# A change to a kernel

A Trainium2 kernel in Tile for eight cores. Each change is traced through the code before it is run; then its result is given, and at the end why.

## The inputs

From the reference program:

~~~python
D_MODEL = 1024
BATCH = 1
SEQ = 1024
DEPTH = 1
N_META = 16
DA_HEADS = 8
DA_HEAD_DIM = 64
DA_VDIM = 2 * DA_HEAD_DIM
DA_WIDTH = DA_HEADS * DA_VDIM
RET_HEADS = 4
RET_QK_DIM = D_MODEL // RET_HEADS
RET_V_DIM = 2 * D_MODEL // RET_HEADS
RET_WIDTH = RET_HEADS * RET_V_DIM
RET_CHUNK = 128
Q_BLOCK = 128
D_FF = 4 * D_MODEL
NORM_EPS = 1e-6
SPLITS = (
    DA_HEADS * 2 * DA_HEAD_DIM,
    DA_HEADS * 2 * DA_HEAD_DIM,
    DA_WIDTH,
    RET_HEADS * RET_QK_DIM,
    RET_HEADS * RET_QK_DIM,
    RET_WIDTH,
    RET_WIDTH,
    D_MODEL,
    D_MODEL,
)
D_IN = sum(SPLITS)
SPLIT_POINTS = tuple(int(c) for c in np.cumsum(SPLITS)[:-1])
kernel_name = "hybrid_diffattn_retention_gated_block"
_drawn_inputs = setup_float32
def setup_float32(seed: int = 0) -> dict:
    key = jax.random.key(0)
    ks = jax.random.split(key, 20)
    f = jnp.float32
    nrm = lambda k, shape, s: jax.random.normal(k, shape, f) * s
    return {
        "x": nrm(ks[0], (BATCH, SEQ, D_MODEL), 1.0),
        "meta_tokens": nrm(ks[1], (N_META, D_MODEL), 1.0),
        "norm_mix_g": 1.0 + nrm(ks[2], (DEPTH, D_MODEL), 0.02),
        "w_in": nrm(ks[3], (DEPTH, D_MODEL, D_IN), D_MODEL ** -0.5),
        "da_lambda_q1": nrm(ks[4], (DEPTH, DA_HEAD_DIM), 0.1),
        "da_lambda_k1": nrm(ks[5], (DEPTH, DA_HEAD_DIM), 0.1),
        "da_lambda_q2": nrm(ks[6], (DEPTH, DA_HEAD_DIM), 0.1),
        "da_lambda_k2": nrm(ks[7], (DEPTH, DA_HEAD_DIM), 0.1),
        "da_head_g": 1.0 + nrm(ks[8], (DEPTH, DA_VDIM), 0.02),
        "w_proj_da": nrm(ks[9], (DEPTH, DA_WIDTH, D_MODEL), DA_WIDTH ** -0.5),
        "w_proj_ret": nrm(ks[10], (DEPTH, RET_WIDTH, D_MODEL), RET_WIDTH ** -0.5),
        "w_out": nrm(ks[11], (DEPTH, D_MODEL, D_MODEL), D_MODEL ** -0.5),
        "norm_mlp_g": 1.0 + nrm(ks[12], (DEPTH, D_MODEL), 0.02),
        "w_up": nrm(ks[13], (DEPTH, D_MODEL, D_FF), D_MODEL ** -0.5),
        "w_down": nrm(ks[14], (DEPTH, D_FF, D_MODEL), D_FF ** -0.5),
        "final_norm_g": 1.0 + nrm(ks[15], (D_MODEL,), 0.02),
    }
def setup_float32(seed=0):
    import zlib
    import numpy as np
    out = dict(_drawn_inputs(seed))
    spreads = {}
    factors = {'norm_mix_g': 2.803,
     'da_lambda_k1': 4.238,
     'da_lambda_q2': 4.444,
     'da_head_g': 6.464,
     'norm_mlp_g': 3.403,
     'final_norm_g': 2.849}
    for name, (base, spread) in spreads.items():
        noise = np.random.default_rng([zlib.crc32(name.encode()), seed]).standard_normal(out[name].shape)
        drawn = base * np.exp(spread * noise) if base else spread * noise
        out[name] = __import__('jax').numpy.asarray(drawn.astype(out[name].dtype))
    for name, factor in factors.items():
        out[name] = (out[name] * factor).astype(out[name].dtype)
    return out
def setup_inputs():
    return {k: jnp.asarray(v).astype(jnp.bfloat16) for k, v in setup_float32(0).items()}
~~~

## The kernel

This version passes the check below.

~~~python
import numpy as np
import ml_dtypes
import concourse.bass as bass
from concourse import mybir
F32 = mybir.dt.float32
BF16 = mybir.dt.bfloat16
ACTF = mybir.ActivationFunctionType
ALU = mybir.AluOpType
AX = mybir.AxisListType
EPS = 1e-6
KB = 1024
P = 128
def input_shard_spec():
    return {}
def _tables():
    ident = np.eye(P, dtype=np.float32)
    q = np.arange(P)[:, None]
    k = np.arange(P)[None, :]
    maskneg = np.where(k <= q, 0.0, -1e30).astype(np.float32)
    mask01 = np.where(k >= q, 1.0, 0.0).astype(np.float32)
    ones = np.ones((P, P), np.float32)
    cmat = np.concatenate([ident, maskneg, mask01, ones], axis=1).astype(ml_dtypes.bfloat16)
    lg = np.log(1.0 - 2.0 ** (-5.0 - np.arange(4, dtype=np.float64)))
    core = np.zeros((8, P, 2), np.float32)
    alib = np.zeros((8, 2, 1040), np.float32)
    kpos = np.concatenate([np.arange(16, 1040), np.arange(16)])
    for c in range(8):
        core[c, :, 0] = lg[c // 2]
        core[c, :, 1] = -lg[c // 2]
        slope = 2.0 ** (-(c + 1.0))
        alib[c, 0] = slope * (kpos // 16) * 16
        alib[c, 1] = slope * (kpos % 16)
    return cmat, core, alib.astype(ml_dtypes.bfloat16)
def kernel(tc, ins, outs):
    nc = tc.nc
    out = outs[0]
    groups = [list(range(8))]
    cmat_np, core_np, alib_np = _tables()
    cmat_d = nc.inline_tensor(cmat_np, name="cmat")
    core_d = nc.inline_tensor(core_np, name="corec")
    alib_d = nc.inline_tensor(alib_np, name="alibc")
    x = ins["x"][0]
    w_in = ins["w_in"][0].rearrange("(ko p) c -> p ko c", p=P)
    with (
        tc.sbuf_pool(name="big", bufs=1) as big,
        tc.sbuf_pool(name="mid", bufs=1) as mid,
        tc.sbuf_pool(name="sb", bufs=1) as sb,
        tc.sbuf_pool(name="st", bufs=4) as st,
        tc.psum_pool(name="pmm", bufs=2) as pmm,
        tc.psum_pool(name="psc", bufs=2) as psc,
        tc.psum_pool(name="ptr", bufs=1) as ptr,
        tc.psum_pool(name="psm", bufs=1) as psm,
        tc.manual_schedule(engines={mybir.EngineType.SP, mybir.EngineType.PE, mybir.EngineType.Activation, mybir.EngineType.DVE}),
    ):
        def bt(name, shape, off_kb, dt=BF16):
            return big.tile(shape, dt, name=name, tag=name, offset=int(off_kb * KB))
        def mt(name, shape, off_b, dt=BF16):
            return mid.tile(shape, dt, name=name, tag=name, offset=off_b)
        pid = nc.sync.partition_id()
        xt = [bt(f"xt{rb}", [P, 1024], 16 + 2 * rb) for rb in range(9)]
        def load_x(rb):
            if rb < 8:
                nc.sync.dma_start(out=xt[rb][:], in_=x[rb * P:(rb + 1) * P, :])
            else:
                nc.sync.dma_start(out=xt[rb][:16], in_=ins["meta_tokens"][:, :])
        cm = sb.tile([P, 4 * P], BF16, name="cm")
        nc.sync.dma_start(out=cm[:], in_=cmat_d[:, :])
        ident, maskneg, mask01, ones = (cm[:, i * P:(i + 1) * P] for i in range(4))
        gmix = sb.tile([P, 8], BF16, name="gmix")
        load_x(0)
        nc.sync.dma_start(out=gmix[:], in_=ins["norm_mix_g"][0].rearrange("(ko p) -> p ko", p=P))
        wv = bt("wv", [P, 8, 384], 80)
        wqa = bt("wqa", [P, 8, 128], 86)
        wka = bt("wka", [P, 8, 128], 88)
        wqr = bt("wqr", [P, 8, 256], 90)
        wkr = bt("wkr", [P, 8, 256], 94)
        wgr = bt("wgr", [P, 8, 256], 98)
        pidx = pid
        nc.sync.dma_start(out=wv[:, :, 0:128], in_=w_in[:, :, bass.ds(pidx * 128 + 2048, 128)])
        nc.sync.dma_start(out=wv[:, :, 128:384], in_=w_in[:, :, bass.ds(pidx * 256 + 5120, 256)])
        for rb in range(1, 4):
            load_x(rb)
        nc.sync.dma_start(out=wqa[:], in_=w_in[:, :, bass.ds(pidx * 128, 128)])
        nc.sync.dma_start(out=wka[:], in_=w_in[:, :, bass.ds(pidx * 128 + 1024, 128)])
        load_x(8)
        for rb in range(4, 8):
            load_x(rb)
        cc = sb.tile([P, 2], F32, name="cc")
        nc.sync.dma_start(out=cc[:], in_=core_d[bass.ds(pidx, 1), :, :].rearrange("o p c -> (o p) c"))
        uT = [bt("uT0", [P, 8, 512], 102), bt("uT1", [P, 8, 512], 110)]
        uTm = bt("uTm", [P, 8, 16], 118)
        qa = [bt(f"qa{c}", [66, 1024], 118.5 + 2 * c) for c in range(2)]
        ka = [bt(f"ka{c}", [66, 1040], 122.5 + 2.5 * c) for c in range(2)]
        qr = bt("qr", [P, 2, 1024], 128)
        kr = bt("kr", [P, 2, 1040], 132)
        v = [bt(f"v{i}", [P, 384], 136.25 + 0.75 * i) for i in range(9)]
        for c in range(2):
            nc.sync.dma_start(out=ka[c][64:66, :], in_=alib_d[bass.ds(pidx, 1), :, :].rearrange("o a k -> (o a) k"))
            nc.gpsimd.memset(qa[c][64:66, :], 1.0)
        lmt = sb.tile([P, 4, 64], BF16, name="lmt")
        for i, n in enumerate(("da_lambda_q1", "da_lambda_k1", "da_lambda_q2", "da_lambda_k2")):
            nc.sync.dma_start(out=lmt[:, i, :], in_=ins[n][0:1, :].broadcast_to([P, 64]))
        hg = sb.tile([P, 1], BF16, name="hg")
        nc.sync.dma_start(out=hg[:], in_=ins["da_head_g"][0].rearrange("(p o) -> p o", o=1))
        nc.sync.dma_start(out=wqr[:], in_=w_in[:, :, bass.ds((pidx >> 1) * 256 + 3072, 256)])
        nc.sync.dma_start(out=wkr[:], in_=w_in[:, :, bass.ds((pidx >> 1) * 256 + 4096, 256)])
        nc.sync.dma_start(out=wgr[:], in_=w_in[:, :, bass.ds(pidx * 256 + 7168, 256)])
        pos = mt("pos", [P, 1040], 0, F32)
        nc.gpsimd.iota(pos[:, 0:1024], [[1, 1024]], base=0, channel_multiplier=0, allow_small_or_imprecise_dtypes=True)
        nc.gpsimd.iota(pos[:, 1024:1040], [[1, 16]], base=-16, channel_multiplier=0, allow_small_or_imprecise_dtypes=True)
        half = sb.tile([P, 8], F32, name="half")
        nc.vector.memset(half[:], -0.5)
        def rsqrt(dst, src, n, w):
            nc.gpsimd.tensor_tensor(dst, src, half[:n, 0:w], ALU.pow)
        op = {}
        xs = {}
        def norm(key, xin, n, tile):
            junk = sb.tile([P, 1024], BF16, name="junk", tag="junk", bufs=1)
            ss = st.tile([P, 1], F32, name="ss")
            nc.scalar.activation(junk[:n], xin[:n], ACTF.Square, scale=1.0 / 32.0, accum_out=ss[:n])
            rs = st.tile([P, 1], F32, name="rs")
            nc.gpsimd.tensor_scalar(ss[:n], ss[:n], EPS, None, ALU.add)
            rsqrt(rs[:n], ss[:n], n, 1)
            nc.vector.tensor_scalar(tile[:n], xin[:n], rs[:n], None, ALU.mult)
            xs[key] = tile
        def flip(key, n, dst, pool, tag):
            pt = pool.tile([P, 8, P], BF16, name="ptp", tag=tag)
            for ko in range(8):
                nc.tensor.transpose(pt[:, ko, :n], xs[key][:n, ko * P:(ko + 1) * P], ident[:n, :n])
            nc.vector.tensor_tensor(dst, pt[:, :, :n], gmix[:, :, None].broadcast_to([P, 8, n]), ALU.mult)
        def ucol(rb):
            return (lambda ko: uTm[:, ko, :]) if rb == 8 else (lambda ko: uT[rb // 4][:, ko, (rb % 4) * P:(rb % 4 + 1) * P])
        def vproj(rb):
            n = 16 if rb == 8 else P
            u = ucol(rb)
            ps = pmm.tile([P, 512], F32, name="ps", tag="mm")
            for ko in range(8):
                nc.tensor.matmul(ps[:n, 0:384], u(ko), wv[:, ko, :], start=ko == 0, stop=ko == 7)
            nc.scalar.activation(v[rb][:n], ps[:n, 0:384], ACTF.Copy)
        def qk_da(w, dst, sc, c):
            ps = pmm.tile([P, 512], F32, name="ps", tag="mm")
            for ko in range(8):
                nc.tensor.matmul(ps[:], w[:, ko, :], uT[c][:, ko, :], start=ko == 0, stop=ko == 7)
            for j in range(2):
                nc.scalar.activation(dst[j][0:64, c * 512:(c + 1) * 512], ps[64 * j:64 * j + 64, :], ACTF.Copy, scale=sc)
        def k_meta():
            ps = pmm.tile([P, 512], F32, name="ps", tag="mm")
            for ko in range(8):
                nc.tensor.matmul(ps[:, 0:16], wka[:, ko, :], uTm[:, ko, :], start=ko == 0, stop=ko == 7)
            for j in range(2):
                nc.scalar.activation(ka[j][0:64, 1024:1040], ps[64 * j:64 * j + 64, 0:16], ACTF.Copy)
        for rb in range(8):
            op[f"A{rb}"] = lambda rb=rb: norm(rb, xt[rb], P, bt(f"xs{rb % 2}", [P, 1024], 43 + 2 * (rb % 2)))
            op[f"B{rb}"] = lambda rb=rb: flip(rb, P, uT[rb // 4][:, :, (rb % 4) * P:(rb % 4 + 1) * P], *((psc, "sc") if rb < 4 else (ptr, "tr")))
        op["A8"] = lambda: norm(8, xt[8], 16, sb.tile([P, 1024], BF16, name="xs", tag="xs"))
        op["B8"] = lambda: flip(8, 16, uTm[:], ptr, "tr")
        for rb in range(9):
            op[f"V{rb}"] = lambda rb=rb: vproj(rb)
        for c in range(2):
            op[f"Q{c}"] = lambda c=c: qk_da(wqa, qa, 0.125, c)
            op[f"K{c}"] = lambda c=c: qk_da(wka, ka, 1.0, c)
        op["Km"] = k_meta
        tabs = {}
        def decay():
            tq = bt("tq", [P, 1024], 34, F32)
            tk = bt("tk", [P, 1040], 38, F32)
            nc.scalar.activation(tq[:], pos[:, 0:1024], ACTF.Exp, scale=cc[:, 0:1])
            nc.scalar.activation(tk[:], pos[:], ACTF.Exp, scale=cc[:, 1:2])
            tabs["q"], tabs["k"] = tq, tk
        op["T"] = decay
        wgt = [bt("wga", [P, 8, 1024], 48), bt("wgb", [P, 8, 1024], 64)]
        for g in range(2):
            nc.sync.dma_start(out=wgt[g][:], in_=w_in[:, :, 9216 + g * 1024:10240 + g * 1024])
        xo = sb.tile([P, 1024], BF16, name="xo")
        nc.sync.dma_start(out=xo[:], in_=x[bass.ds(pid * P, P), :])
        wpa = bt("wpa", [P, 8, 1024], 0)
        nc.sync.dma_start(out=wpa[:], in_=ins["w_proj_da"][0].rearrange("(ko p) c -> p ko c", p=P))
        wpr = [bt(f"wpr{g}", [P, 8, 1024], 16 + 16 * g) for g in range(2)]
        def load_wpr(g):
            nc.sync.dma_start(out=wpr[g][:], in_=ins["w_proj_ret"][0].rearrange("(ko p) c -> p ko c", p=P)[:, 8 * g:8 * g + 8, :])
        load_wpr(0)
        gmlp = sb.tile([P, 8], BF16, name="gmlp")
        nc.sync.dma_start(out=gmlp[:], in_=ins["norm_mlp_g"][0].rearrange("(ko p) -> p ko", p=P))
        fgb = sb.tile([P, 1024], BF16, name="fgb")
        nc.sync.dma_start(out=fgb[:], in_=ins["final_norm_g"].rearrange("(o c) -> o c", o=1).broadcast_to([P, 1024]))
        lpr = sb.tile([P, 2, 64], F32, name="lpr")
        nc.vector.tensor_tensor(lpr[:], lmt[:, 0:4:2, :], lmt[:, 1:4:2, :], ALU.mult)
        lsum = sb.tile([P, 2], F32, name="lsum")
        nc.vector.tensor_reduce(lsum[:], lpr[:], AX.X, ALU.add)
        lex = sb.tile([P, 2], F32, name="lex")
        nc.scalar.activation(lex[:], lsum[:], ACTF.Exp)
        nlam = sb.tile([P, 1], F32, name="nlam")
        nc.vector.scalar_tensor_tensor(nlam[:], lex[:, 1:2], -0.2, lex[:, 0:1], ALU.add, ALU.subtract)
        gs = sb.tile([P, 1], F32, name="gs")
        nc.vector.tensor_scalar(gs[:], hg[:], 0.8, None, ALU.mult)
        send_a = sb.tile([P, 8, P], BF16, name="send_a")
        recv_a = sb.tile([P, 8, P], BF16, name="recv_a")
        at = {}
        def scores(i):
            n = 128 * (i + 1)
            w = n + 16
            e = [mt(f"e{c}{i % 2}", [P, 1040], 2080 * (2 * c + i % 2)) for c in range(2)]
            s2 = st.tile([P, 2], F32, name="s2")
            for c in range(2):
                sc = psc.tile([P, 1024], F32, name="sc", tag="sc")
                q = qa[c][:, i * P:(i + 1) * P]
                hi = min(w, 1024)
                for a in range(0, hi, 512):
                    b = min(a + 512, n)
                    last = n <= a + 512
                    if b > a:
                        nc.tensor.matmul(sc[:, a:b], q, ka[c][:, a:b], start=True, stop=not last)
                    if last and a < n:
                        nc.tensor.matmul(sc[:, n - P:n], ident, maskneg, start=False, stop=True)
                    if n < 1024 and a <= n < a + 512:
                        nc.tensor.matmul(sc[:, n:w], q, ka[c][:, 1024:1040], start=True, stop=True)
                nm = st.tile([P, 2], F32, name="nm")
                nc.vector.tensor_reduce(nm[:, 0:1], sc[:, 0:hi], AX.X, ALU.max, negate=True)
                if n == 1024:
                    sm = psm.tile([P, 16], F32, name="sm", tag="sm")
                    nc.tensor.matmul(sm[:], q, ka[c][:, 1024:1040], start=True, stop=True)
                    nc.vector.tensor_reduce(nm[:, 1:2], sm[:], AX.X, ALU.max, negate=True)
                    nc.vector.tensor_tensor(nm[:, 0:1], nm[:, 0:1], nm[:, 1:2], ALU.min)
                    sp = st.tile([P, 2], F32, name="sp")
                    nc.scalar.activation(e[c][:, 0:1024], sc[:], ACTF.Exp, bias=nm[:, 0:1], accum_out=sp[:, 0:1])
                    nc.scalar.activation(e[c][:, 1024:1040], sm[:], ACTF.Exp, bias=nm[:, 0:1], accum_out=sp[:, 1:2])
                    nc.vector.tensor_tensor(s2[:, c:c + 1], sp[:, 0:1], sp[:, 1:2], ALU.add)
                else:
                    nc.scalar.activation(e[c][:, 0:w], sc[:, 0:w], ACTF.Exp, bias=nm[:, 0:1], accum_out=s2[:, c:c + 1])
            at[i] = [e, s2]
        def combine(i):
            e, s2 = at[i]
            w = 128 * (i + 1) + 16
            r2 = st.tile([P, 2], F32, name="r2")
            nc.vector.reciprocal(r2[:], s2[:])
            cf = st.tile([P, 1], F32, name="cf")
            nc.vector.scalar_tensor_tensor(cf[:], s2[:, 0:1], nlam[:], r2[:, 1:2], ALU.mult, ALU.mult)
            nc.vector.scalar_tensor_tensor(e[0][:, 0:w], e[1][:, 0:w], cf[:], e[0][:, 0:w], ALU.mult, ALU.add)
            at[i] = [e, r2]
        def a_flip(i):
            e, r2 = at[i]
            n = 128 * (i + 1)
            pt = ptr.tile([P, 8, P], BF16, name="pt", tag="tr")
            for j in range(i + 1):
                nc.tensor.transpose(pt[:, j, :], e[0][:, j * P:(j + 1) * P], ident)
            aT = mt(f"aT{i % 2}", [P, 9, P], 8320 + 2304 * (i % 2))
            nc.scalar.activation(aT[:, 0:i + 1, :], pt[:, 0:i + 1, :], ACTF.Copy)
            pm = psm.tile([16, P], BF16, name="pm", tag="sm")
            nc.tensor.transpose(pm[:], e[0][:, n:n + 16], ident)
            nc.vector.tensor_copy(aT[0:16, 8, :], pm[:])
            at[i] = [aT, r2]
        def a_out(i):
            aT, r2 = at[i]
            po = psm.tile([P, P], F32, name="po", tag="sm")
            for j in range(i + 1):
                nc.tensor.matmul(po[:], aT[:, j, :], v[j][:, 0:P], start=j == 0, stop=False)
            nc.tensor.matmul(po[:], aT[0:16, 8, :], v[8][0:16, 0:P], start=False, stop=True)
            jk = sb.tile([P, P], BF16, name="jk", tag="jk", bufs=2)
            so = st.tile([P, 1], F32, name="so")
            nc.scalar.activation(jk[:], po[:], ACTF.Square, scale=r2[:, 0:1], accum_out=so[:])
            ro = st.tile([P, 2], F32, name="ro")
            nc.gpsimd.tensor_scalar(ro[:, 0:1], so[:], 1.0 / 128.0, EPS, ALU.mult, ALU.add)
            rsqrt(ro[:, 1:2], ro[:, 0:1], P, 1)
            yb = sb.tile([P, P], BF16, name="yb", tag="yb", bufs=2)
            nc.vector.tensor_scalar(yb[:], po[:], ro[:, 1:2], r2[:, 0:1], ALU.mult, ALU.mult)
            at[i] = yb
        def a_send(i):
            py = psm.tile([P, P], BF16, name="py", tag="sm")
            nc.tensor.transpose(py[:], at[i][:], ident)
            nc.scalar.activation(send_a[:, i, :], py[:], ACTF.Copy, scale=gs[:])
        for i in range(8):
            for t, f in zip("smtoy", (scores, combine, a_flip, a_out, a_send)):
                op[f"{t}{i}"] = lambda i=i, f=f: f(i)
        sg = sb.tile([P, 2, 1024], BF16, name="sg", tag="sg")
        def ret_proj(w, dst, tab, c, d):
            ps = pmm.tile([P, 512], F32, name="ps", tag="mm")
            for ko in range(8):
                nc.tensor.matmul(ps[:], w[:, ko, d * P:(d + 1) * P], uT[c][:, ko, :], start=ko == 0, stop=ko == 7)
            nc.vector.tensor_tensor(dst[:, d, c * 512:(c + 1) * 512], ps[:], tabs[tab][:, c * 512:(c + 1) * 512], ALU.mult)
        def kr_meta():
            for d in range(2):
                ps = pmm.tile([P, 512], F32, name="ps", tag="mm")
                for ko in range(8):
                    nc.tensor.matmul(ps[:, 0:16], wkr[:, ko, d * P:(d + 1) * P], uTm[:, ko, :], start=ko == 0, stop=ko == 7)
                nc.vector.tensor_tensor(kr[:, d, 1024:1040], ps[:, 0:16], tabs["k"][:, 1024:1040], ALU.mult)
        def gr_proj(c, d):
            ps = pmm.tile([P, 512], F32, name="ps", tag="mm")
            for ko in range(8):
                nc.tensor.matmul(ps[:], wgr[:, ko, d * P:(d + 1) * P], uT[c][:, ko, :], start=ko == 0, stop=ko == 7)
            th = sb.tile([P, 512], F32, name="th", tag="th", bufs=2)
            nc.scalar.activation(th[:], ps[:], ACTF.Tanh, scale=0.5)
            nc.vector.scalar_tensor_tensor(sg[:, d, c * 512:(c + 1) * 512], th[:], 1.0, ps[:], ALU.add, ALU.mult)
        for c in range(2):
            for d in range(2):
                op[f"q{c}{d}"] = lambda c=c, d=d: ret_proj(wqr, qr, "q", c, d)
                op[f"k{c}{d}"] = lambda c=c, d=d: ret_proj(wkr, kr, "k", c, d)
                op[f"g{c}{d}"] = lambda c=c, d=d: gr_proj(c, d)
        op["km"] = kr_meta
        wup_d = ins["w_up"][0].rearrange("(ko p) c -> p ko c", p=P)
        wup = {}
        def load_up(g):
            wup[g] = bt(f"up{g}", [P, 8, 1024], 80 + 16 * g)
            nc.sync.dma_start(out=wup[g][:], in_=wup_d[:, :, g * 1024:(g + 1) * 1024])
        def a2a(send, recv):
            with tc.collective(replica_groups=groups, shared_outs=[recv[:]], sems=1) as cx:
                inc = cx.remote_dma_broadcast_einops(recv[:], send[:], remote_sem=cx.sems[0], rearrange="R P S F -> S P R F")
                cx.wait_inc(cx.sems[0], inc, acquire=[recv[:]])
        op["L"] = lambda: (load_wpr(1), load_up(0), load_up(1), load_up(2))
        op["CA"] = lambda: a2a(send_a, recv_a)
        send_r = sb.tile([P, 8, 258], BF16, name="send_r", tag="send_r")
        recv_r = sb.tile([P, 8, 258], BF16, name="recv_r")
        rt = {}
        units = [(c, kb) for c in range(2) for kb in [8] + list(range(4 * c + 4))]
        def ret_s(u):
            c, kb = units[u]
            if kb == 8:
                rt["o", c] = psc.tile([P, 2, 512], F32, name="po2", tag="sc")
            kp = 16 if kb == 8 else P
            c0 = 0 if kb == 8 else max(0, kb * P - c * 512)
            ps = pmm.tile([P, 512], F32, name="ps", tag="mm")
            for d in range(2):
                nc.tensor.matmul(ps[:kp, c0:512], kr[:, d, kb * P:kb * P + kp], qr[:, d, c * 512 + c0:(c + 1) * 512], start=d == 0, stop=d == 1)
            pT = mt(f"pT{u % 4}", [P, 512], 12928 + 1024 * (u % 4))
            f0 = c0
            if kb != 8 and kb >= 4 * c:
                nc.vector.scalar_tensor_tensor(pT[:, c0:c0 + P], ps[:, c0:c0 + P], 1.0 / 16.0, mask01, ALU.mult, ALU.mult)
                f0 = c0 + P
            if f0 < 512:
                if f0 == 0 and u % 2:
                    nc.vector.tensor_scalar(pT[:kp, f0:512], ps[:kp, f0:512], 1.0 / 16.0, None, ALU.mult)
                else:
                    nc.scalar.activation(pT[:kp, f0:512], ps[:kp, f0:512], ACTF.Copy, scale=1.0 / 16.0)
            rt[u] = pT, kp, c0
        def ret_o(u):
            c, kb = units[u]
            pT, kp, c0 = rt[u]
            for e_ in range(2):
                nc.tensor.matmul(rt["o", c][:, e_, c0:512], v[kb][:kp, P + e_ * P:2 * P + e_ * P], pT[:kp, c0:512], start=kb == 8, stop=kb == 4 * c + 3)
        def ret_y(c):
            po2 = rt["o", c]
            osq = sb.tile([P, 2, 512], BF16, name="osq", tag="mT")
            for a in range(2):
                b = 1 - a
                nc.scalar.activation(osq[:, a, :], po2[:, a, :], ACTF.Square)
                nc.vector.tensor_tensor(
                    send_r[:, 4 * c:4 * c + 4, b * P:(b + 1) * P],
                    po2[:, b, :].rearrange("p (s r) -> p s r", s=4),
                    sg[:, b, c * 512:(c + 1) * 512].rearrange("p (s r) -> p s r", s=4), ALU.mult)
            rt["q", c] = osq
        def ret_z(c):
            osq = rt["q", c]
            ps2 = psm.tile([P, 4], F32, name="ps2", tag="sm")
            for j in range(4):
                for e_ in range(2):
                    nc.tensor.matmul(ps2[:, j:j + 1], osq[:, e_, j * P:(j + 1) * P], ones[:, 0:1], start=e_ == 0, stop=e_ == 1)
            nc.vector.tensor_copy(send_r[:, 4 * c:4 * c + 4, 256], ps2[:, 0:4])
            nc.vector.tensor_tensor(send_r[:, 4 * c:4 * c + 4, 257], ps2[:, 0:4], send_r[:, 4 * c:4 * c + 4, 256], ALU.subtract)
        for u in range(len(units)):
            op[f"r{u}"] = lambda u=u: ret_s(u)
            op[f"w{u}"] = lambda u=u: ret_o(u)
        for c in range(2):
            op[f"Y{c}"] = lambda c=c: ret_y(c)
            op[f"Z{c}"] = lambda c=c: ret_z(c)
        op["CR"] = lambda: a2a(send_r, recv_r)
        uo = sb.tile([P, 8, P], BF16, name="uo", tag="uo")
        tg = {}
        def gate(g):
            tg[g] = mt(f"tg{g}", [P, 8, P], 8320 + 2304 * g)
            pg = psc.tile([P, 8, P], F32, name="pg", tag="sc")
            for cb in range(8):
                for ko in range(8):
                    nc.tensor.matmul(pg[:, cb, :], wgt[g][:, ko, cb * P:(cb + 1) * P], uo[:, ko, :], start=ko == 0, stop=ko == 7)
                if cb % 4 == 3:
                    hs = slice(cb - 3, cb + 1)
                    nc.scalar.activation(tg[g][:, hs, :], pg[:, hs, :], ACTF.Tanh, scale=0.5)
        op["XA"] = lambda: norm("o", xo, P, sb.tile([P, 1024], BF16, name="xs", tag="xs"))
        op["XB"] = lambda: flip("o", P, uo[:], ptr, "tr")
        op["G0"] = lambda: gate(0)
        op["G1"] = lambda: gate(1)
        plan = """
            A0 A1 B0 A2 B1 V0 A3 B2 V1 A8 B3 V2 A4 V3 T Q0 B8 K0 V8 Km
            A5 B4 s0 V4 A6 B5 m0 V5 t0 s1 A7 B6 o0 V6 m1 t1 y0 B7 s2 o1 V7 m2 t2 y1 s3 o2
            Q1 m3 t3 y2 K1 o3 s4 y3
            q00 m4 q01 t4 s5 k00 o4 k01 m5 y4 t5 s6 q10 o5 q11 km m6 y5 t6 s7 k10 o6 k11 m7 y6 t7 L
            g00 o7 g01 XA y7 CA g10 XB g11
            r0 r1 w0 r2 w1 r3 w2 r4 w3 r5 w4 Y0 r6 w5 r7 Z0 w6 r8 w7 r9 w8 r10 w9 r11 w10 r12 w11 r13 w12 w13 Y1
            G0 Z1 CR G1
        """
        for t in plan.split():
            op[t]()
        wo = bt("wo", [P, 8, 1024], 48)
        nc.sync.dma_start(out=wo[:], in_=ins["w_out"][0].rearrange("(ko p) c -> p ko c", p=P))
        load_up(3)
        wdn_d = ins["w_down"][0].rearrange("(ko p) c -> p ko c", p=P)
        wdn = [bt(f"dn{g}", [P, 8, 1024], o) for g, o in enumerate((64, 0, 16, 32))]
        for g in range(4):
            nc.sync.dma_start(out=wdn[g][:], in_=wdn_d[:, 8 * g:8 * g + 8, :])
        rr = st.tile([P, 8], F32, name="rr")
        nc.vector.tensor_reduce(rr[:, 0:4], recv_r[:, :, 256:258].rearrange("p (h s) c -> p h s c", s=2), AX.XY, ALU.add)
        nc.vector.tensor_scalar(rr[:, 0:4], rr[:, 0:4], 4.0 / 512.0, 4.0 * EPS, ALU.mult, ALU.add)
        rsqrt(rr[:, 4:8], rr[:, 0:4], P, 4)
        dg = sb.tile([P, 4, P], BF16, name="dg")
        for h in range(4):
            nc.vector.tensor_scalar(dg[:, h, :], ident, rr[:, 4 + h:5 + h], None, ALU.mult)
        prb = pmm.tile([P, 4, P], F32, name="prb", tag="mm")
        yr = sb.tile([P, 8, 2, P], BF16, name="yr", tag="sg")
        g1 = mt("g1", [P, 8, P], 12928, F32)
        pa = psc.tile([P, 8, P], F32, name="pa", tag="sc")
        for cb in range(8):
            for h in range(8):
                nc.tensor.matmul(pa[:, cb, :], wpa[:, h, cb * P:(cb + 1) * P], recv_a[:, h, :], start=h == 0, stop=h == 7)
            if cb == 3:
                nc.tensor.matmul(prb[:].rearrange("p a b -> p (a b)"), ones, dg[:].rearrange("p a b -> p (a b)"), start=True, stop=True)
                for h in range(4):
                    nc.vector.tensor_tensor(
                        yr[:, 2 * h:2 * h + 2, :, :].rearrange("p s e r -> p (s e) r"),
                        recv_r[:, 2 * h:2 * h + 2, 0:256].rearrange("p s (e r) -> p s e r", e=2),
                        prb[:, h, None, None, :].broadcast_to([P, 2, 2, P]), ALU.mult)
        for h in range(2):
            nc.vector.scalar_tensor_tensor(g1[:, 4 * h:4 * h + 4, :], tg[0][:, 4 * h:4 * h + 4, :], 1.0, pa[:, 4 * h:4 * h + 4, :], ALU.add, ALU.mult)
        mT = sb.tile([P, 8, P], BF16, name="mT", tag="mT")
        pr = psc.tile([P, 8, P], F32, name="pr", tag="sc")
        for cb in range(8):
            for k in range(16):
                nc.tensor.matmul(pr[:, cb, :], wpr[k // 8][:, k % 8, cb * P:(cb + 1) * P], yr[:, k // 2, k % 2, :], start=k == 0, stop=k == 15)
            if cb % 4 == 3:
                hs = slice(cb - 3, cb + 1)
                g2 = sb.tile([P, 4, P], F32, name="g2", tag="th", bufs=2)
                nc.vector.scalar_tensor_tensor(g2[:], tg[1][:, hs, :], 1.0, pr[:, hs, :], ALU.add, ALU.mult)
                nc.vector.tensor_tensor(mT[:, hs, :], g1[:, hs, :], g2[:], ALU.add)
        h2 = sb.tile([P, 1024], F32, name="h2", tag="send_r")
        hb = sb.tile([P, 1024], BF16, name="hb", tag="xs")
        u2 = sb.tile([P, 8, P], BF16, name="u2", tag="uo")
        hT = mt("hT", [P, 32, P], 0)
        ph = psc.tile([P, 2, 512], F32, name="ph", tag="sc")
        for kk in range(2):
            for n in range(2):
                cs = slice(n * 512, (n + 1) * 512)
                for k in range(4 * kk, 4 * kk + 4):
                    nc.tensor.matmul(ph[:, n, :], mT[:, k, :], wo[:, k, cs], start=k == 0, stop=k == 7)
                if kk:
                    nc.vector.scalar_tensor_tensor(hb[:, cs], ph[:, n, :], 0.5, xo[:, cs], ALU.mult, ALU.add)
        pu = [pmm.tile([P, 512], F32, name="ps", tag="mm") for _ in range(2)]
        def up(f, ps, kos):
            for j in range(4):
                fb = 4 * f + j
                for ko in kos:
                    nc.tensor.matmul(ps[:, j * P:(j + 1) * P], wup[fb // 8][:, ko, (fb % 8) * P:(fb % 8 + 1) * P], u2[:, ko, :], start=ko == 0 and j == 0, stop=ko == 7 and j == 3)
        def relu2(f, ps):
            rl = sb.tile([P, 512], F32, name="rl", tag="th", bufs=2)
            nc.scalar.activation(rl[:], ps[:], ACTF.Relu)
            nc.vector.tensor_tensor(hT[:, 4 * f:4 * f + 4, :].rearrange("p a r -> p (a r)"), rl[:], rl[:], ALU.mult)
        for n in range(2):
            pt = ptr.tile([P, 4, P], BF16, name="pt", tag="tr") if n == 0 else psm.tile([P, 4, P], BF16, name="pt1", tag="sm")
            hs = slice(4 * n, 4 * n + 4)
            if n:
                for f in range(2):
                    up(f, pu[f], range(4))
            for k in range(4):
                nc.tensor.transpose(pt[:, k, :], hb[:, (4 * n + k) * P:(4 * n + k + 1) * P], ident)
            nc.vector.tensor_tensor(u2[:, hs, :], pt[:], gmlp[:, hs, None].broadcast_to([P, 4, P]), ALU.mult)
        for n in range(2):
            cs = slice(n * 512, (n + 1) * 512)
            nc.vector.scalar_tensor_tensor(h2[:, cs], ph[:, n, :], 0.5, xo[:, cs], ALU.mult, ALU.add)
        for f in range(8):
            if f < 2:
                up(f, pu[f], range(4, 8))
                relu2(f, pu[f])
            else:
                ps = pmm.tile([P, 512], F32, name="ps", tag="mm")
                up(f, ps, range(8))
                relu2(f, ps)
        junk = sb.tile([P, 1024], BF16, name="junk", tag="junk", bufs=1)
        ss = st.tile([P, 1], F32, name="ss")
        nc.scalar.activation(junk[:], h2[:], ACTF.Square, scale=1.0 / 32.0, accum_out=ss[:])
        rs2 = sb.tile([P, 1], F32, name="rs2")
        nc.vector.tensor_scalar(rs2[:], ss[:], EPS, None, ALU.add)
        nc.vector.reciprocal(rs2[:], rs2[:])
        pd = psc.tile([P, 2, 512], F32, name="pd", tag="sc")
        y = sb.tile([P, 1024], F32, name="y", tag="sg")
        yf = sb.tile([P, 1024], F32, name="yf", tag="th2")
        ob = sb.tile([P, 1024], BF16, name="ob", tag="xs")
        s3 = st.tile([P, 2], F32, name="s3")
        for n in range(2):
            cs = slice(n * 512, (n + 1) * 512)
            for fb in range(32):
                nc.tensor.matmul(pd[:, n, :], hT[:, fb, :], wdn[fb // 8][:, fb % 8, cs], start=fb == 0, stop=fb == 31)
            nc.vector.scalar_tensor_tensor(y[:, cs], pd[:, n, :], rs2[:], h2[:, cs], ALU.mult, ALU.add)
            junk = sb.tile([P, 1024], BF16, name="junk", tag="junk", bufs=1)
            nc.scalar.activation(junk[:, cs], y[:, cs], ACTF.Square, scale=1.0 / 32.0, accum_out=s3[:, n:n + 1])
            nc.vector.tensor_tensor(yf[:, cs], y[:, cs], fgb[:, cs], ALU.mult)
        r3 = st.tile([P, 2], F32, name="r3")
        nc.gpsimd.tensor_tensor(r3[:, 0:1], s3[:, 0:1], s3[:, 1:2], ALU.add)
        nc.gpsimd.tensor_scalar(r3[:, 0:1], r3[:, 0:1], EPS, None, ALU.add)
        rsqrt(r3[:, 1:2], r3[:, 0:1], P, 1)
        nc.vector.tensor_scalar(ob[:, 0:640], yf[:, 0:640], r3[:, 1:2], None, ALU.mult)
        nc.scalar.activation(ob[:, 640:1024], yf[:, 640:1024], ACTF.Copy, scale=r3[:, 1:2])
        every = bt("every", [P, 8, 1024], 80)
        with tc.collective(replica_groups=groups, shared_outs=[every[:]], sems=1) as c3:
            inc = c3.remote_dma_broadcast_einops(every[:], ob[:], remote_sem=c3.sems[0], repeat="R P F -> S P R F")
            c3.wait_inc(c3.sems[0], inc, acquire=[every[:]])
        nc.sync.dma_start(out=out[0].rearrange("(r p) f -> p r f", p=P), in_=every[:])
~~~

## The check

Each version is built for the chip and then run in the instruction-level simulator with its race detector on. The run must end, and the outputs must be finite and agree with the reference within bounds. A version can fail by a data race, a semaphore race, a deadlock, NaN or inf, wrong values, a read of memory that it has not written, or a refusal by the build. The simulator fills memory that was never written with NaN and refuses most reads of bytes that still belong to an earlier tile. Tile gives a tile its slot at its first write; tiles of one tag take their slots in the order in which the code first writes them, while other ready work may be reordered; a deadlock over slots is found when the kernel is built.

## Change 1, to the kernel above

~~~diff
--- before.py
+++ after.py
@@ -68,6 +68,7 @@
         ident, maskneg, mask01, ones = (cm[:, i * P:(i + 1) * P] for i in range(4))
         gmix = sb.tile([P, 8], BF16, name="gmix")
         load_x(0)
+        load_x(1)
         nc.sync.dma_start(out=gmix[:], in_=ins["norm_mix_g"][0].rearrange("(ko p) -> p ko", p=P))
         wv = bt("wv", [P, 8, 384], 80)
         wqa = bt("wqa", [P, 8, 128], 86)
@@ -78,12 +79,12 @@
         pidx = pid
         nc.sync.dma_start(out=wv[:, :, 0:128], in_=w_in[:, :, bass.ds(pidx * 128 + 2048, 128)])
         nc.sync.dma_start(out=wv[:, :, 128:384], in_=w_in[:, :, bass.ds(pidx * 256 + 5120, 256)])
-        for rb in range(1, 4):
+        for rb in range(2, 6):
             load_x(rb)
         nc.sync.dma_start(out=wqa[:], in_=w_in[:, :, bass.ds(pidx * 128, 128)])
         nc.sync.dma_start(out=wka[:], in_=w_in[:, :, bass.ds(pidx * 128 + 1024, 128)])
         load_x(8)
-        for rb in range(4, 8):
+        for rb in range(6, 8):
             load_x(rb)
         cc = sb.tile([P, 2], F32, name="cc")
         nc.sync.dma_start(out=cc[:], in_=core_d[bass.ds(pidx, 1), :, :].rearrange("o p c -> (o p) c"))
@@ -114,15 +115,19 @@
             nc.gpsimd.tensor_tensor(dst, src, half[:n, 0:w], ALU.pow)
         op = {}
         xs = {}
-        def norm(key, xin, n, tile):
+        def rstd(dst, src, n, w):
+            nc.gpsimd.tensor_scalar(dst, src, EPS, None, ALU.add)
+            rsqrt(dst, dst, n, w)
+        def norm_sq(key, n):
             junk = sb.tile([P, 1024], BF16, name="junk", tag="junk", bufs=1)
             ss = st.tile([P, 1], F32, name="ss")
-            nc.scalar.activation(junk[:n], xin[:n], ACTF.Square, scale=1.0 / 32.0, accum_out=ss[:n])
+            nc.scalar.activation(junk[:n], xs[key][:n], ACTF.Square, scale=1.0 / 32.0, accum_out=ss[:n])
             rs = st.tile([P, 1], F32, name="rs")
-            nc.gpsimd.tensor_scalar(ss[:n], ss[:n], EPS, None, ALU.add)
-            rsqrt(rs[:n], ss[:n], n, 1)
-            nc.vector.tensor_scalar(tile[:n], xin[:n], rs[:n], None, ALU.mult)
-            xs[key] = tile
+            rstd(rs[:n], ss[:n], n, 1)
+            xs["r", key] = rs
+        def norm_mul(key, n, dst):
+            nc.vector.tensor_scalar(dst[:n], xs[key][:n], xs["r", key][:n], None, ALU.mult)
+            xs[key] = dst
         def flip(key, n, dst, pool, tag):
             pt = pool.tile([P, 8, P], BF16, name="ptp", tag=tag)
             for ko in range(8):
@@ -150,9 +155,13 @@
             for j in range(2):
                 nc.scalar.activation(ka[j][0:64, 1024:1040], ps[64 * j:64 * j + 64, 0:16], ACTF.Copy)
         for rb in range(8):
-            op[f"A{rb}"] = lambda rb=rb: norm(rb, xt[rb], P, bt(f"xs{rb % 2}", [P, 1024], 43 + 2 * (rb % 2)))
-            op[f"B{rb}"] = lambda rb=rb: flip(rb, P, uT[rb // 4][:, :, (rb % 4) * P:(rb % 4 + 1) * P], *((psc, "sc") if rb < 4 else (ptr, "tr")))
-        op["A8"] = lambda: norm(8, xt[8], 16, sb.tile([P, 1024], BF16, name="xs", tag="xs"))
+            xs[rb] = xt[rb]
+            op[f"A{rb}"] = lambda rb=rb: norm_sq(rb, P)
+            op[f"N{rb}"] = lambda rb=rb: norm_mul(rb, P, xt[rb])
+            op[f"B{rb}"] = lambda rb=rb: flip(rb, P, uT[rb // 4][:, :, (rb % 4) * P:(rb % 4 + 1) * P], psc, "sc")
+        xs[8] = xt[8]
+        op["A8"] = lambda: norm_sq(8, 16)
+        op["N8"] = lambda: norm_mul(8, 16, xt[8])
         op["B8"] = lambda: flip(8, 16, uTm[:], ptr, "tr")
         for rb in range(9):
             op[f"V{rb}"] = lambda rb=rb: vproj(rb)
@@ -183,16 +192,18 @@
         nc.sync.dma_start(out=gmlp[:], in_=ins["norm_mlp_g"][0].rearrange("(ko p) -> p ko", p=P))
         fgb = sb.tile([P, 1024], BF16, name="fgb")
         nc.sync.dma_start(out=fgb[:], in_=ins["final_norm_g"].rearrange("(o c) -> o c", o=1).broadcast_to([P, 1024]))
-        lpr = sb.tile([P, 2, 64], F32, name="lpr")
-        nc.vector.tensor_tensor(lpr[:], lmt[:, 0:4:2, :], lmt[:, 1:4:2, :], ALU.mult)
-        lsum = sb.tile([P, 2], F32, name="lsum")
-        nc.vector.tensor_reduce(lsum[:], lpr[:], AX.X, ALU.add)
-        lex = sb.tile([P, 2], F32, name="lex")
-        nc.scalar.activation(lex[:], lsum[:], ACTF.Exp)
         nlam = sb.tile([P, 1], F32, name="nlam")
-        nc.vector.scalar_tensor_tensor(nlam[:], lex[:, 1:2], -0.2, lex[:, 0:1], ALU.add, ALU.subtract)
         gs = sb.tile([P, 1], F32, name="gs")
-        nc.vector.tensor_scalar(gs[:], hg[:], 0.8, None, ALU.mult)
+        def lam_op():
+            lpr = sb.tile([P, 2, 64], F32, name="lpr")
+            nc.vector.tensor_tensor(lpr[:], lmt[:, 0:4:2, :], lmt[:, 1:4:2, :], ALU.mult)
+            lsum = sb.tile([P, 2], F32, name="lsum")
+            nc.vector.tensor_reduce(lsum[:], lpr[:], AX.X, ALU.add)
+            lex = sb.tile([P, 2], F32, name="lex")
+            nc.scalar.activation(lex[:], lsum[:], ACTF.Exp)
+            nc.vector.scalar_tensor_tensor(nlam[:], lex[:, 1:2], -0.2, lex[:, 0:1], ALU.add, ALU.subtract)
+            nc.vector.tensor_scalar(gs[:], hg[:], 0.8, None, ALU.mult)
+        op["LM"] = lam_op
         send_a = sb.tile([P, 8, P], BF16, name="send_a")
         recv_a = sb.tile([P, 8, P], BF16, name="recv_a")
         at = {}
@@ -231,8 +242,9 @@
         def combine(i):
             e, s2 = at[i]
             w = 128 * (i + 1) + 16
-            r2 = st.tile([P, 2], F32, name="r2")
-            nc.vector.reciprocal(r2[:], s2[:])
+            r2 = st.tile([P, 3], F32, name="r2")
+            nc.vector.reciprocal(r2[:, 0:2], s2[:])
+            nc.vector.tensor_scalar(r2[:, 2:3], r2[:, 0:1], 128.0 ** -0.5, None, ALU.mult)
             cf = st.tile([P, 1], F32, name="cf")
             nc.vector.scalar_tensor_tensor(cf[:], s2[:, 0:1], nlam[:], r2[:, 1:2], ALU.mult, ALU.mult)
             nc.vector.scalar_tensor_tensor(e[0][:, 0:w], e[1][:, 0:w], cf[:], e[0][:, 0:w], ALU.mult, ALU.add)
@@ -257,10 +269,9 @@
             nc.tensor.matmul(po[:], aT[0:16, 8, :], v[8][0:16, 0:P], start=False, stop=True)
             jk = sb.tile([P, P], BF16, name="jk", tag="jk", bufs=2)
             so = st.tile([P, 1], F32, name="so")
-            nc.scalar.activation(jk[:], po[:], ACTF.Square, scale=r2[:, 0:1], accum_out=so[:])
+            nc.scalar.activation(jk[:], po[:], ACTF.Square, scale=r2[:, 2:3], accum_out=so[:])
             ro = st.tile([P, 2], F32, name="ro")
-            nc.gpsimd.tensor_scalar(ro[:, 0:1], so[:], 1.0 / 128.0, EPS, ALU.mult, ALU.add)
-            rsqrt(ro[:, 1:2], ro[:, 0:1], P, 1)
+            rstd(ro[:, 1:2], so[:], P, 1)
             yb = sb.tile([P, P], BF16, name="yb", tag="yb", bufs=2)
             nc.vector.tensor_scalar(yb[:], po[:], ro[:, 1:2], r2[:, 0:1], ALU.mult, ALU.mult)
             at[i] = yb
@@ -373,16 +384,16 @@
                 if cb % 4 == 3:
                     hs = slice(cb - 3, cb + 1)
                     nc.scalar.activation(tg[g][:, hs, :], pg[:, hs, :], ACTF.Tanh, scale=0.5)
-        op["XA"] = lambda: norm("o", xo, P, sb.tile([P, 1024], BF16, name="xs", tag="xs"))
+        xs["o"] = xo
+        op["XA"] = lambda: norm_sq("o", P)
+        op["XN"] = lambda: norm_mul("o", P, sb.tile([P, 1024], BF16, name="xs", tag="xs"))
         op["XB"] = lambda: flip("o", P, uo[:], ptr, "tr")
         op["G0"] = lambda: gate(0)
         op["G1"] = lambda: gate(1)
         plan = """
-            A0 A1 B0 A2 B1 V0 A3 B2 V1 A8 B3 V2 A4 V3 T Q0 B8 K0 V8 Km
-            A5 B4 s0 V4 A6 B5 m0 V5 t0 s1 A7 B6 o0 V6 m1 t1 y0 B7 s2 o1 V7 m2 t2 y1 s3 o2
-            Q1 m3 t3 y2 K1 o3 s4 y3
-            q00 m4 q01 t4 s5 k00 o4 k01 m5 y4 t5 s6 q10 o5 q11 km m6 y5 t6 s7 k10 o6 k11 m7 y6 t7 L
-            g00 o7 g01 XA y7 CA g10 XB g11
+            A0 A1 N0 B0 N1 A2 B1 A3 V0 N2 B2 V1 N3 A4 B3 V2 A8 N4 A5 V3 B4 N8 N5 A6 Q0 B5 N6 A7 K0 B8 B6 N7 V8 LM T Km B7
+            s0 V4 m0 s1 V5 t0 m1 o0 s2 V6 y0 t1 m2 V7 o1 s3 Q1 y1 t2 m3 K1 o2 q00 s4 y2 t3 k00 m4 o3 q01 s5 y3 t4 k01 m5 o4 q10 s6
+            y4 t5 k10 m6 o5 q11 s7 y5 t6 k11 XA m7 o6 km g00 XN y6 t7 g01 o7 XB g10 y7 CA g11 L
             r0 r1 w0 r2 w1 r3 w2 r4 w3 r5 w4 Y0 r6 w5 r7 Z0 w6 r8 w7 r9 w8 r10 w9 r11 w10 r12 w11 r13 w12 w13 Y1
             G0 Z1 CR G1
         """
@@ -491,8 +502,7 @@
             nc.vector.tensor_tensor(yf[:, cs], y[:, cs], fgb[:, cs], ALU.mult)
         r3 = st.tile([P, 2], F32, name="r3")
         nc.gpsimd.tensor_tensor(r3[:, 0:1], s3[:, 0:1], s3[:, 1:2], ALU.add)
-        nc.gpsimd.tensor_scalar(r3[:, 0:1], r3[:, 0:1], EPS, None, ALU.add)
-        rsqrt(r3[:, 1:2], r3[:, 0:1], P, 1)
+        rstd(r3[:, 1:2], r3[:, 0:1], P, 1)
         nc.vector.tensor_scalar(ob[:, 0:640], yf[:, 0:640], r3[:, 1:2], None, ALU.mult)
         nc.scalar.activation(ob[:, 640:1024], yf[:, 640:1024], ACTF.Copy, scale=r3[:, 1:2])
         every = bt("every", [P, 8, 1024], 80)
~~~

### Trace

1. Hunks in order.
 - Loads: `load_x(1)` moves ahead of `gmix`; the loops become 2..5, then 8, then 6..7 (`xt` at 16 to 34 KiB, SP queue).
 - `norm` is split into `norm_sq` (`junk`, `ss`, `rs`) and `norm_mul`, with a helper `rstd`.
 - The lambdas write `xt` in place; `xs0`/`xs1` (43 to 47 KiB) vanish; B4..B7 move from `ptr` to `psc`.
 - The lambda arithmetic moves into `lam_op` (`LM`).
 - `r2` becomes [P,3].
 - `a_out` uses `r2[:, 2:3]` and `rstd`.
 - `XA` is split with `XN`.
 - The plan is reordered and `L` moves to the end of its line group.
 - The final norm uses `rstd`.

2. Loads. The indices issued are 0, 1, 2..5, 8, 6, 7: nine tiles, each once. `xt[8][:16]` is the only part written, and `norm_sq(8, 16)`, `norm_mul(8, 16, ...)` and `flip(8, 16, ...)` all slice `:16`. No unwritten row is read.

3. `rstd(dst, src)`: the add writes `dst`, then `rsqrt(dst, dst, n, w)` raises it to `half[:n, 0:w]` in place. All operands are F32 SBUF on GpSimd, with no PSUM. Both instructions touch the same partitions and Tile tracks the dependency on the tile. `so` and `s3` are SBUF tiles too. In `ro`, column 0 is now never written; the only reads are `ro[:, 1:2]`. Closed by `rstd(ro[:, 1:2], so[:], P, 1)`.

4. Does the square scale still match? Previously the sum of (po·r)² was multiplied by 1/128. Now the scale is r·128^-0.5, and squaring gives r²/128, so EPS is added to the same value. `nc.vector.tensor_scalar(r2[:, 2:3], r2[:, 0:1], 128.0 ** -0.5, ...)` writes column 2 after the reciprocal writes columns 0:2. `yb` still uses column 0. Values are preserved apart from rounding.

5. In-place `norm_mul`. `tensor_scalar(dst[:n], xs[key][:n], rs...)` with `dst` equal to `xt[rb]`: input and output coincide exactly. The Trainium skill's VectorE page warns about output that *partially* overlaps its input under 2-port modes; with exact coincidence each port writes only the elements it itself read. `norm_sq` reads `xt` before, on ScalarE, and the `rs` dependency through GpSimd puts `N` after that activation's accumulator. For key "o", `XN` writes a new `xs` tile, so `xo` stays raw for `xo[:, cs]` in the residual.

6. `xt` lives longer, and `load_wpr(0)` (16 to 32 KiB) stands in the code before the plan. Can the SP queue block something that B7 needs? `wpr[0]` needs the release of xt0..xt7, whose last accessor is now B7's transpose rather than the norm multiply. Loads ahead of it on SP: `cm`, `gmix`, `wv`, `wqa`, `wka`, `cc`, `ka` rows, `lmt`, `hg`, `wqr`, `wkr`, `wgr`, `wgt`, `xo`, `wpa`. Ops up to B7 need only x, `wv`, `wqa`, `wka`, `cc`, `lmt`, `hg`, all of these ahead. Behind it are `gmlp`, `fgb`, used at the tail. No cycle. The N writes go to a tile already holding its slot, and its release waits for all accessors, so `wpr` cannot overwrite it early.

7. Ring of `rs`, four slots. Allocation order: 0,1,2,3,4,8,5,6,7,o. The fifth (4) needs N0, the sixth (8) N1, the seventh (5) N2, the eighth (6) N3, the ninth (7) N4. The plan text `N3 A4 B3 V2 A8 N4 A5 V3 B4 N8 N5 A6` has each N earlier than the A that reuses its slot. The last, o, needs N8. No slot cycle.

8. Order of A, N, B, V. `A0 A1 N0 B0 N1 A2 B1 A3 V0 N2 B2 V1 N3 A4 B3`: each N follows its A, each B its N, each V its B. Later, `B5 N6 A7 K0 B8 B6 N7 V8 LM T Km B7`: B6 follows N6, V8 follows B8, B7 follows N7, Km follows B8. Q0 and K0 come after B3. V4..V7 follow B4..B7. All 9 A, N, B, V are present.

9. PSUM. Totals are unchanged: mm 2, sc 4, tr 1, sm 1 banks. `ptp` is [P,8,128] BF16, 2 KiB, in a 4 KiB `sc` slot. B0..B7 all precede s0; B(k) needs B(k-2)'s DVE multiply, earlier on DVE. B8 and XB use `tr`; t7 precedes XB. Every `sm` tile of the plan's ops (po, pm, py, sm, ps2) is written and last read inside one op, so the single buffer never waits on later code.

10. Attention reuse by hand. `e` parity slots: s2 follows t0, s3 follows t1 (`t1 m2 V7 o1 s3`), s4 follows t2, s7 follows t5 (`t5 k10 m6 o5 q11 s7`). `aT` parity slots: t2 follows o0, t5 follows o3, t7 follows o5. `yb` with two buffers: o7 comes after y6. `r2` lives from m to o, at most three at a time in four slots. s4 needs `qa`/`ka` columns 512 on: Q1 and K1 stand before it. o(i) needs V(i): V7 precedes o1.

11. Mid overlay: `pos` (0 to 4160 bytes) against `e00`, `e01`. T, the only reader of `pos`, stands before s0. `tq`/`tk` at 34 to 42.1 KiB clear `xt[8]`, which ends at 34. T precedes q00, k00, km.

12. `LM` runs before m0 and y0, so `nlam` and `gs` are written first. Its inputs `lmt`, `hg` are loaded. `lpr`, `lsum`, `lex` are local to it.

13. `L` after `CA g11`. wpr1 (32 to 48) needs xt8, tq, tk done: k11, km, q11 are earlier. up0..up2 (80 to 128) need `wv`..`wgr`, `uT`, `uTm`, `qa`, `ka`: last readers are g11, s7, XB-independent projections, all before. CA comes after y7, so all eight `send_a` columns are written. `wup` entries exist before `up()` uses them. Moving L behind CA on SP makes nothing wait for later code.

14. Could a projection be lost by the reorder? q00, q01, q10, q11, k00, k01, k10, k11, km, g00, g01, g10, g11, XA, XN, XB are all present before r0. m7, t7, o7, y7 follow s7 in order.

15. No fault was found. The riskiest new access is the in-place write of `xt` while `wpr[0]` shares its bytes; it is closed by the slot release, which waits for B7's transposes, and by the loads B7 needs standing ahead of `load_wpr(0)`. A pass is forecast.

Verdict before the run: it passes the check (chance of passing: 89 in 100).

### Result

The version passed the check.

## Why change 1 passed

A near version deadlocked:

~~~text
concourse.bass_interp.DeadlockException: Deadlock detected!
Tile e00_460 (needed by I-469, InstActivation from kernel.py::240) is waiting for a slot of tag 'e00' (without tag= or offset=, a tile's tag is its name) of pool 'mid' (bufs=1); live tiles on the bytes of that tag's free slots: pos_188.
Tile sc_496 (needed by I-497, InstMatmult from kernel.py::223) is waiting for a slot of tag 'sc' (without tag= or offset=, a tile's tag is its name) of pool 'psc' (bufs=2); all of that tag's slots are held by sc_463, sc_470.
If the tiles on a line above must be live at the same time, raise bufs= for their tag or give some of them another tag.
[cut]
~~~

From that version to this one:

~~~diff
--- before.py
+++ after.py
@@ -392,6 +392,6 @@
         op["G1"] = lambda: gate(1)
         plan = """
-            A0 A1 N0 B0 N1 A2 B1 A3 V0 N2 B2 V1 N3 A4 B3 V2 A8 N4 A5 V3 B4 N8 N5 A6 Q0 B5 N6 A7 K0 B8 B6 N7 V8 LM Km B7
-            s0 V4 m0 s1 V5 t0 m1 o0 s2 V6 y0 t1 m2 V7 o1 s3 Q1 y1 t2 m3 K1 T o2 q00 s4 y2 t3 k00 m4 o3 q01 s5 y3 t4 k01 m5 o4 q10 s6
+            A0 A1 N0 B0 N1 A2 B1 A3 V0 N2 B2 V1 N3 A4 B3 V2 A8 N4 A5 V3 B4 N8 N5 A6 Q0 B5 N6 A7 K0 B8 B6 N7 V8 LM T Km B7
+            s0 V4 m0 s1 V5 t0 m1 o0 s2 V6 y0 t1 m2 V7 o1 s3 Q1 y1 t2 m3 K1 o2 q00 s4 y2 t3 k00 m4 o3 q01 s5 y3 t4 k01 m5 o4 q10 s6
             y4 t5 k10 m6 o5 q11 s7 y5 t6 k11 XA m7 o6 km g00 XN y6 t7 g01 o7 XB g10 y7 CA g11 L
             r0 r1 w0 r2 w1 r3 w2 r4 w3 r5 w4 Y0 r6 w5 r7 Z0 w6 r8 w7 r9 w8 r10 w9 r11 w10 r12 w11 r13 w12 w13 Y1
~~~

The place where it could most easily have broken is the overlay in `mid`. `pos` is 1040 × 4 = 4160 bytes at offset 0, and `e00` and `e01` occupy bytes 0 to 2080 and 2080 to 4160. `decay` (op `T`) holds the last reads of `pos`: two Exp activations. The first writes of `e00` and `e01` are Exp activations in s0 and s1.

The plan line ending `V8 LM T Km B7` puts both `decay` activations before s0, so `pos` can be released first.

The near version had `K1 T o2`. The message says `e00_460`, needed by an InstActivation, waits on bytes of the live tile `pos_188`. That activation is s0's Exp. `tc.manual_schedule` lists Activation, so the reads that would free `pos` very likely stood behind it on the same engine. The second line, `sc_496`, is likely the consequence: s0's two `sc` tiles, unread by the blocked Exp, leave s1 none.

The deciding rule, from the message, is that a tile gets no slot while a live tile covers its bytes. That Activation keeps trace order under `manual_schedule` is inferred from the code and the message. The kernel before change 1 was protected likewise, by `V3 T Q0` ahead of s0. The build found the near version's deadlock, so no program existed.

On a chip. No chip run of this version is shown, and a pass in the simulator leaves that open.

The trace in hindsight. The forecast was right. Step 11 decided it: "T, the only reader of `pos`, stands before s0", with the right bytes; it did not add that both sides run on Activation.

Step 6 is false in "Ops up to B7 need only x, `wv`, `wqa`, `wka`, `cc`, `lmt`, `hg`": every flip also reads `ident` from `cm`, and `gmix`. Both load ahead of `load_wpr(0)`, so the conclusion stands.

Step 10's "at most three at a time" is a loose bound: m and o alternate after `m0`, `m1`, `o0`, so two `r2` tiles are live.

Step 13's "Moving L behind CA on SP" rests on the collective's queueing, which is not printed. The pass settles the slot doubts of steps 6, 7, 9 and 10 for the build and simulator.

To carry over. When a plan of operations is reordered under a manual schedule, list tiles sharing bytes through explicit offsets and check that the old tile's last reader precedes the new tile's first writer when both run on one listed engine, and, when they run on different engines, that the last reader needs neither that writer nor anything behind it on its engine.
